# A change to a kernel

A Trainium2 kernel in raw Bass. Each change is traced through the code before it is run; then its result is given, and at the end why.

## The inputs

From the reference program:

~~~python
D_MODEL = 1024
BATCH = 1
SEQ = 256
DEPTH = 2
GRID_W = 64
CTX_LEN = 256
N_MIXERS = 2
NORM_EPS = 1e-6
MLA_HEADS = 16
Q_LORA = 384
KV_LORA = 256
QK_NOPE = 64
QK_ROPE = 32
V_DIM = 64
ROPE_BASE = 10000.0
Q_BLOCK = 128
HY_ORDER = 2
HY_EMB = 33
HY_BANDS = (HY_EMB - 1) // 2
HY_FFN = 64
HY_SHORT = 3
HY_TARGET = 1e-2
HY_FAST_PCT = 0.3
HY_SLOW_PCT = 1.5
PEER_HEADS = 8
PEER_NK = 128
PEER_EXPERTS = PEER_NK * PEER_NK
PEER_DK = 256
PEER_TOPK = 16
PEER_CHUNK = 512
kernel_name = "hybrid_mla_hyena_peer_diffusion_block"
~~~

The reference program's inputs, by name, type and shape:

~~~text
x: float32 [1, 256, 1024]
c: float32 [1, 1024]
ctx: float32 [1, 256, 1024]
c_ctx: float32 [1024]
mod_w: float32 [2, 1024, 6144]
mod_b: float32 [2, 6144]
norm_mix_g: float32 [2, 1024]
norm_ffn_g: float32 [2, 1024]
final_g: float32 [1024]
mla_w_dkv: float32 [1, 1024, 672]
mla_q_norm_g: float32 [1, 384]
mla_w_uq: float32 [1, 384, 1536]
mla_kv_norm_g: float32 [1, 256]
mla_w_ukv: float32 [1, 256, 2048]
mla_w_o: float32 [1, 1024, 1024]
hy_w_in: float32 [1, 1024, 3072]
hy_conv_w: float32 [1, 3, 3072]
hy_conv_b: float32 [1, 3072]
hy_w1: float32 [1, 33, 64]
hy_b1: float32 [1, 64]
hy_w2: float32 [1, 64, 64]
hy_b2: float32 [1, 64]
hy_w3: float32 [1, 64, 64]
hy_b3: float32 [1, 64]
hy_w4: float32 [1, 64, 4096]
hy_sin_freq: float32 [1, 64]
hy_deltas: float32 [1, 2, 1024]
hy_bias: float32 [1, 2, 1024]
hy_w_out: float32 [1, 1024, 1024]
peer_wq: float32 [2, 1024, 2048]
peer_keys: float32 [2, 8, 2, 128, 128]
peer_u: float32 [2, 16384, 1024]
peer_v: float32 [2, 16384, 1024]
~~~

## The kernel

This version passes the check below. Parts that the changes do not touch are left out, as marked.

~~~python
from contextlib import ExitStack, contextmanager
import math
import numpy as np
import concourse.bass as bass
from concourse import mybir
from concourse.alu_op_type import AluOpType as ALU
ACT = mybir.ActivationFunctionType
F32 = mybir.dt.float32
F32R = mybir.dt.float32r
U32 = mybir.dt.uint32
AX = mybir.AxisListType
P = 128
D = 1024
DC = D // P
T = 256
TT = T // P
EPS = 1e-6
HEADS, NOPE, ROPE, VD = 16, 64, 32, 64
QK = NOPE + ROPE
QL, KVL = 384, 256
QC, KC = QL // P, KVL // P
DKV = QC + KC + 1
# ... lines 23 to 25 left out
ORDER, FFN, EMB = 2, 64, 33
RAW, SPLIT = 4, 4
MODS = 6 * DC
SCALE = QK ** -0.5
# ... lines 30 to 42 left out
FIRST = {}
_at = 0
for _n, _w in STREAM:
    FIRST[_n] = _at
# ... lines 47 to 50 left out
FILTER_GROUPS = 2 * ORDER
MOD_BESIDE = (1, 4, 6, 9, 12, 14)
U_TOPK = TT * PH * RAW
U_GATED = U_TOPK + RAW
# ... lines 55 to 60 stand in the diff
    def link(self, ins):
        ins.then_inc(self.sem, 1)
        if self.i is None:
            self.n += 1
            self.eng.wait_ge(self.sem, self.n)
        else:
            self.k += 1
            self.eng.wait_ge(self.sem, self.i * self.per + (self.n + self.k))
# ... lines 69 to 76 left out
def build(nc, a, spectra, out):
    with ExitStack() as ctx:
        def sb(name, shape, dt=F32):
            return ctx.enter_context(nc.sbuf_tensor(name, shape, dt))
        sems = {}
        def sem(name):
            if name not in sems:
                sems[name] = ctx.enter_context(nc.semaphore(name))
            return sems[name]
        x = sb("x", [P, DC, T])
        h_hi = sb("h_hi", [P, DC, T], F32R)
        h_lo = sb("h_lo", [P, DC, T], F32R)
# ... lines 89 to 96 left out
        mod = sb("mod", [P, 2 * MODS])
        modc = sb("modc", [P, 2 * DC])
# ... lines 99 to 101 left out
        gain = sb("gain", [P, 5 * DC])
# ... lines 103 to 107 left out
        ones = sb("ones", [P, P])
        zero = sb("zero", [P, 8])
        rstd = sb("rstd", [P, 512])
        arena_off = (nc.sbuf_base + 31) // 32 * 32
        arena = sb("arena", [P, NK * T])
        ps = ctx.enter_context(nc.psum_tensor("ps", [P, 8, 512], F32))
# ... lines 114 to 127 left out
        def col(name, k, rows=P):
            return cols[0:rows, COLS[name][0] + k:COLS[name][0] + k + 1]
        at = 0
        def take(*shape):
            nonlocal at
            v = cut(at, *shape)
            at += int(np.prod(shape))
            return v
        cx = take(DC, T)
        tmp = take(DC, T)
# ... lines 138 to 141 left out
        lat_flat = take(DKV * 512)
        lat = lat_flat.rearrange("p (a b) -> p a b", a=DKV)
# ... lines 144 to 146 left out
        w_uq = take(QC, HEADS, P)
        v_keys = w_uq.rearrange("p a b c -> p (a b c)")[:, 0:4 * D].rearrange("p (a b) -> p a b", a=4)
        w_uk = take(KC, HEADS // 2, P)
        f_out = w_uq.rearrange("p a b c -> p (a b c)")[:, 4 * D:6 * D].rearrange("p (a b) -> p a b", a=4)
# ... lines 151 to 158 stand in the diff
        rope_c = take(2, T)
        k_heads = take(4, 512)
        c_at = at
        probs = take(2, 512)
        probs_t = take(2, 4, T)
        decay = take(TT, 512)
# ... lines 165 to 183 stand in the diff
        k_both = take(2, TT * ORDER * D)
        k_re, k_im = (k_both[:, part, :].rearrange("p (a b c) -> p a b c", a=TT, b=ORDER) for part in range(2))
        spectra_at = at
        take(8 * D)
        u_re = cut(spectra_at, TT, D)
        u_im = cut(spectra_at + 2 * D, TT, D)
        y_re = cut(spectra_at + 4 * D, TT, D)
        y_im = cut(spectra_at + 6 * D, TT, D)
        tr_z = take(TT, D)
        zz = take(DC, T)
# ... lines 194 to 201 left out
        newton = sb("newton", [P, 2 * T])
# ... lines 203 to 228 left out
        got = sb("got", [P, 8])
# ... lines 230 to 232 left out
        def load_chunk(sp, name, index, n, i=0):
            if n >= RAW:
                sp.wait_ge(sem("w_lo_a_ready"), i * RAW + (n - RAW + 1))
                sp.wait_ge(sem("w_lo_b_ready"), i * RAW + (n - RAW + 1))
            sp.dma_start(raw[:, n % RAW, :], a[name][bass.ds(index, 1), :, :].rearrange("o p n -> p (o n)")).then_inc(raw_sem(n), 16)
        def half_of(n, k):
            return (2 * n + k) % SPLIT, slice(k * D // 2, (k + 1) * D // 2)
        def hi_chunk(act, n, i=0):
            act.wait_ge(raw_sem(n), i * 16 + 16 * (n // RAW + 1))
            for k in range(2):
                s, part = half_of(n, k)
                if 2 * n + k >= SPLIT:
                    act.wait_ge(sem("w_used"), i * 2 * RAW + (2 * n + k - SPLIT + 1))
                act.activation(w_hi[:, s, :], raw[:, n % RAW, part], ACT.Copy).then_inc(sem("w_hi_ready"), 1)
# ... lines 247 to 265 left out
            s = (2 * n + c // 4) % SPLIT
            return w_hi[:, s, (c % 4) * P:(c % 4 + 1) * P], w_lo[:, s, (c % 4) * P:(c % 4 + 1) * P]
# ... lines 268 to 274 stand in the diff
                    pe.wait_ge(sem("w_lo_a_ready"), i * RAW + (n + 1))
                if first == cut_at:
# ... lines 277 to 282 stand in the diff
                        last = pe.matmul(o, wl, rh[:, c, :], start=False, stop=(c == DC - 1))
                if end % (DC // 2) == 0:
                    last.then_inc(sem("w_used"), 1)
# ... lines 286 to 292 stand in the diff
            k = l * MODS + part * DC + c
            return mod[:, k:k + 1]
        @block.sync
        def _(sp):
            def load_mod(k, slot=None, i=None):
                k -= MODS_FIRST
                if i is None:
                    if k >= 2:
                        sp.wait_ge(sem("mod_used"), k - 1)
                    src = a["mod_w"][k]
                else:
                    sp.wait_ge(sem("mod_used"), i * 6 + (k - 1))
                    src = a["mod_w"][bass.ds(i * 6 + k, 1), :, :].rearrange("o p n -> p (o n)")
                sp.dma_start(mod_raw[:, k % 2, :], src).then_inc(sem(f"mod_landed_{k % 2}"), 16)
# ... lines 307 to 311 left out
            sp.dma_start(c_pair[:, :, :], a["c_pair"]).then_inc(sem("c_pair_landed"), 16)
            for j in range(3):
                first, end = PE_GROUPS[j]
                sp.dma_start(pe_places[j], a["mod_first_pe"][:, first:end, :]).then_inc(sem(f"mod_pe_landed_{j}"), 16)
                first, end = DVE_GROUPS[j]
                sp.dma_start(dve_places[j], a["mod_first_dve"][:, first - MODS_PE:end - MODS_PE, :]).then_inc(sem(f"mod_dve_landed_{j}"), 16)
            sp.wait_ge(sem("mod_dve_used"), 1)
            for k in range(DKV):
                load_chunk(sp, "dkv", k, k)
            sp.wait_ge(sem("mod_dve_used"), 2)
# ... lines 322 to 328 left out
            for l in range(2):
# ... lines 330 to 335 left out
                sp.wait_ge(sem("gates_done_0"), 1)
                with sp.Fori(0, NK // 16) as i:
                    for u in range(16):
                        n = n0 + u
                        sp.wait_ge(sem("w_lo_a_ready"), i * 16 + (n - RAW + 1))
                        sp.wait_ge(sem("w_lo_b_ready"), i * 16 + (n - RAW + 1))
                        sp.dma_start(raw[:, n % RAW, :], a["v0"][bass.ds(i * 16 + u, 1), :, :].rearrange("o p n -> p (o n)"))\
                          .then_inc(raw_sem(n), 16)
                        if u in MOD_BESIDE:
# ... lines 345 to 359 stand in the diff
            pool.memset(ones[:, :], 1.0).then_inc(sem("ones_ready"), 1)
            pool.dma_start(cols[:, :], a["cols"]).then_inc(sem("cols_landed"), 16)
            for dst, src in ((zfeat[0:EMB, :], "zfeat"), (w1[0:EMB, :], "w1"), (w23[0:FFN, :], "w23"), (fcol[0:FFN, :], "fcol")):
                pool.dma_start(dst, a[src]).then_inc(sem("mlp_landed"), 16)
# ... lines 364 to 374 left out
            def load_w4(g):
                pool.dma_start(f_w4[0:FFN, g % 2, :, :], a["w4"][:, g // 2, :, g % 2, :]).then_inc(sem(f"w4_landed_{g % 2}"), 16)
# ... lines 377 to 412 left out
        def _(act):
            def square(k, src, dst):
# ... lines 415 to 425 stand in the diff
            act.activation(c_pair_exp[:, :, :], c_pair[:, :, :], ACT.Exp, scale=-1.0).then_inc(sem("c_pair_exp_ready"), 1)
            for k, dst in enumerate((silu, silu_c)):
                act.wait_ge(sem("silu_spread"), k + 1)
                act.activation(dst[:, 0:D], ps[:, 1 + 2 * k:3 + 2 * k, :].rearrange("p a b -> p (a b)"), ACT.Copy).then_inc(sem("silu_ready"), 1)
            act.wait_ge(sem("x_landed"), 16)
            square(0, x[:, :, :], tmp)
            act.wait_ge(sem("cx_landed"), 16)
# ... lines 433 to 460 stand in the diff
                               ACT.Copy).then_inc(sem("q_nope_ready"), 1)
            for k in range(8):
                act.wait_ge(sem("v_ready"), k + 1)
                act.activation(v_keys[:, k // 2, (k % 2) * 512:(k % 2 + 1) * 512], ps[:, 3 + k % 2, :], ACT.Copy)\
# ... lines 465 to 478 left out
            def spectrum_copy(g, j):
# ... lines 480 to 482 left out
                act.activation(f_out[:, j, :], ps[:, 0, :], ACT.Copy).then_inc(sem("kf_copied"), 1)
# ... lines 484 to 490 left out
            def exponentials(u):
# ... lines 492 to 494 left out
                act.activation(probs[:, u % 2, :], ps[:, 2 + u % 2, :], ACT.Exp, bias=smax[:, u % 8:u % 8 + 1],
                               scale=SCALE, accum_out=smax[:, 8 + u % 8:9 + u % 8]).then_inc(sem("exp_ready"), 1)
# ... lines 497 to 503 left out
            def output_copy(hh):
                o = (hh % 2) * VD
                act.wait_ge(sem("o_ready"), hh + 1)
                act.activation(h_hi[o:o + VD, hh // 2, :], ps[0:VD, 6 + hh % 2, 0:T], ACT.Copy).then_inc(sem("o_hi_ready"), 1)
# ... lines 508 to 511 left out
            for u in range(STEPS):
# ... lines 513 to 522 left out
                if j == 3:
                    if p % 2 == 0:
                        magnitudes(p // 2)
                    else:
                        spectrum_copy(p // 2, 3)
# ... lines 528 to 540 stand in the diff
                    multiplied(act, n0 + u, i)
                    act.activation(q_all[:, bass.ds(i * RAW + u, 1), :], ps[:, 4 + u, 0:T].unsqueeze(1), ACT.Copy)\
                       .then_inc(sem(f"q_all_ready_{l}"), 1)
                hi_chunk(act, n0)
                with act.Fori(0, HP // RAW - 1) as i:
                    for u in range(RAW):
                        hi_chunk(act, n0 + u + 1, i)
# ... lines 548 to 592 left out
                for u in range(RAW):
                    if u < RAW - 1:
                        hi_chunk(act, n0 + NK - RAW + u + 1)
                    gelu_beside(GATE_STEPS - 1, u)
                n0 = FIRST[f"v{l}"]
                act.wait_ge(sem(f"gates_done_{l}"), 1)
                with act.Fori(0, NK // RAW) as i:
                    for u in range(RAW):
                        hi_chunk(act, n0 + u, i)
                        act.activation(h_hi[:, u, :], acts[:, bass.ds(i * RAW + u, 1), :].rearrange("p o t -> p (o t)"), ACT.Copy)\
# ... lines 603 to 613 stand in the diff
                if m >= 2:
                    act.wait_ge(sem("conv_done"), m - 1)
                act.activation(pad[:, m % 2, 1:T + 1], ps[:, 4 + m % 4, 0:T], ACT.Copy).then_inc(sem("p_copied"), 1)
            act.wait_ge(sem("pad_ready"), 1)
            for m in range(3 * DC):
                hi_chunk(act, n0 + m)
# ... lines 620 to 622 left out
            for o in range(ORDER):
                for k in range(4):
                    act.wait_ge(sem("z_turned"), 4 * o + k + 1)
                    act.activation(tr_z[:, k // 2, (k % 2) * 512:(k % 2) * 512 + 512], ps[:, 4 + k % 4, :], ACT.Copy)\
# ... lines 627 to 629 left out
                for k in range(8):
                    part, kt, half = k // 4, (k // 2) % 2, k % 2
# ... lines 632 to 655 stand in the diff
                for m in range(first, end):
                    for c in range(DC):
# ... lines 658 to 660 left out
            def network(k):
                if k == 0:
                    pe.wait_ge(sem("mlp_landed"), 16 * 4)
                    w, src = w1[0:EMB, :], zfeat[0:EMB, :]
                else:
                    pe.wait_ge(sem("sin_ready"), k)
                    w, src = w23[0:FFN, (k - 1) * FFN:k * FFN], arg[0:FFN, 2, :]
                pe.matmul(ps[0:FFN, 6, k % 2 * T:(k % 2 + 1) * T], w, src, start=True, stop=True).then_inc(sem("ffn_ready"), 1)
            pe.wait_ge(sem("silu_pair_ready"), 1)
            pe.wait_ge(sem("ident_landed"), 16)
            for k in range(2):
                for c in range(DC):
                    last = pe.matmul(ps[:, 1 + 2 * k + c // 4, (c % 4) * P:(c % 4 + 1) * P], c_pair[:, c, k:k + 1].broadcast_to([P, P]), ident[:, :],
# ... lines 674 to 676 left out
            pe.wait_ge(sem("ones_ready"), 1)
            sums(0, tmp, DC, T)
# ... lines 679 to 695 stand in the diff
            for p in range(HEADS // 2):
                if p >= 2:
                    pe.wait_ge(sem("q_nope_ready"), p - 1)
                    pe.wait_ge(sem("q_rope_ready"), p - 1)
                for j in range(2):
                    for c in range(QC):
                        last = pe.matmul(ps[:, 1 + p % 2, j * T:(j + 1) * T], w_uq[:, c, 2 * p + j, :], cq[:, c, :],
                                         start=(c == 0), stop=(c == QC - 1))
                last.then_inc(sem("q_ready"), 1)
            pe.wait_ge(sem("ckv_ready"), 1)
# ... lines 706 to 738 left out
            def filter_product(g, j):
                if j == 0:
# ... lines 741 to 743 left out
                    else:
                        pe.wait_ge(sem("sin_ready"), 3)
# ... lines 746 to 757 left out
            def filter_spectrum(g, j):
# ... lines 759 to 763 left out
                part, kt = j // 2, j % 2
# ... lines 765 to 784 left out
            for u in range(STEPS):
# ... lines 786 to 792 left out
                if u % 2 == 0 and u:
                    mix(u // 2 - 1)
# ... lines 795 to 811 stand in the diff
                        product(pe, n0 + u, [(ps[:, 4 + u, 0:T], h_hi, h_lo)], i)
                pe.wait_ge(sem("keys_landed"), 16 * (l + 1))
# ... lines 814 to 854 left out
                with pe.Fori(0, NK // RAW) as i:
                    for u in range(RAW):
                        n = n0 + u
                        pe.wait_ge(sem(f"g_lo_ready_{l}"), i * RAW + (u + 1))
                        for k in range(2):
                            pe.wait_ge(sem("w_lo_b_ready" if k else "w_lo_a_ready"), i * RAW + (n + 1))
                            for c in range(4 * k, 4 * k + 4):
                                o = ps[:, c // 2, (c % 2) * T:(c % 2 + 1) * T]
                                wh, wl = block_of(n, c)
                                pe.matmul(o, wh, h_hi[:, u, :], start=False, stop=False, skip_group_check=True)
# ... lines 865 to 879 stand in the diff
                    pe.wait_ge(sem("conv_done"), DC)
                    pe.wait_ge(sem("p_copied"), 3 * DC)
                    src = conv
                else:
                    pe.wait_ge(sem("z_ready"), DC)
                    src = zz
                for k in range(4):
                    for j in range(4):
                        last = pe.transpose(ps[:, 4 + k, j * P:(j + 1) * P], src[:, (k % 2) * 4 + j, (k // 2) * P:(k // 2 + 1) * P], ident[:, :])
                    last.then_inc(sem("z_turned"), 1)
                pe.wait_ge(sem("tr_z_ready"), 4 * (o + 1))
                for k in range(8):
                    part, kt, half = k // 4, (k // 2) % 2, k % 2
# ... lines 893 to 899 left out
                for c in range(DC):
                    if c >= 4:
                        pe.wait_ge(sem("z_ready"), DC * o + c - 3)
                    for k in range(4):
                        part, kt = k // 2, k % 2
# ... lines 905 to 916 stand in the diff
            link = ch.link
            def b_cols(name, k, n):
                return cols[:, COLS[name][0] + k:COLS[name][0] + k + n]
# ... lines 920 to 948 stand in the diff
            dve.tensor_tensor(c_pair[:, :, :], c_pair[:, :, :], c_pair_exp[:, :, :], ALU.mult).then_inc(sem("silu_pair_ready"), 1)
            def network(k):
                r, t1 = arg[0:FFN, 0, :], arg[0:FFN, 1, :]
                dve.wait_ge(sem("mlp_landed"), 16 * 4)
                dve.wait_ge(sem("ffn_ready"), k + 1)
                link(dve.tensor_scalar(r, ps[0:FFN, 6, k % 2 * T:(k % 2 + 1) * T], fcol[0:FFN, k:k + 1], fcol[0:FFN, 3:4], ALU.add, ALU.mult))
                link(dve.tensor_scalar(t1, r, 1 / (2 * math.pi), MAGIC, ALU.mult, ALU.add))
                link(dve.tensor_scalar(t1, t1, MAGIC, None, ALU.subtract))
                for part in (TWO_PI_1, TWO_PI_2, TWO_PI_3):
                    link(dve.scalar_tensor_tensor(out=r, in0=t1, scalar=-part, in1=r, op0=ALU.mult, op1=ALU.add))
                dve.tensor_scalar(r, r, 3.1415925, -3.1415925, ALU.min, ALU.max).then_inc(sem("arg_ready"), 1)
            def dot(k, slot, dst):
                dve.tensor_tensor_reduce(mod_raw[:, slot, :], mod_raw[:, slot, :], silu[:, :], 1.0, 0.0, ALU.mult, ALU.add, dst)\
# ... lines 962 to 967 stand in the diff
                    w = dve_places[j][:, m - first, :]
                    link(dve.tensor_tensor_reduce(junk, w, silu_c, 1.0, 0.0, ALU.mult, ALU.add, modc[:, m:m + 1]))
                    last = dve.tensor_tensor_reduce(w, w, silu[:, :], 1.0, 0.0, ALU.mult, ALU.add, mod[:, m:m + 1])
# ... lines 971 to 975 left out
            dve.tensor_tensor(mod[:, 0:MODS_PE], both[:, :, 0], b_cols("mod_b", 0, MODS_PE), ALU.add)
            dve.tensor_tensor(modc[:, 0:MODS_PE], both[:, :, 1], b_cols("mod_b", 0, MODS_PE), ALU.add)
            late = slice(MODS_PE, MODS_FIRST)
            dve.tensor_tensor(mod[:, late], mod[:, late], b_cols("mod_b", MODS_PE, MODS_FIRST - MODS_PE), ALU.add)
            link(dve.tensor_tensor(modc[:, late], modc[:, late], b_cols("mod_b", MODS_PE, MODS_FIRST - MODS_PE), ALU.add))
# ... lines 981 to 999 stand in the diff
            link(dve.tensor_tensor(rope_c[NOPE:QK, 0, :], lr[NOPE:QK, 0:T], rope[NOPE:QK, :], ALU.mult))
            for s in range(4):
                dve.tensor_tensor(k_heads[NOPE:QK, s, 0:T], rope_s[NOPE:QK, 0, :], rope_c[NOPE:QK, 0, :], ALU.add)
# ... lines 1003 to 1013 left out
            def row_max(u):
# ... lines 1015 to 1019 left out
                dve.tensor_scalar(smax[:, k:k + 1], smax[:, 24 + k:25 + k], -SCALE, None, ALU.mult).then_inc(sem("max_ready"), 1)
            def norm_probs(u):
# ... lines 1022 to 1024 left out
                dve.tensor_scalar(probs[:, u % 2, :], probs[:, u % 2, :], smax[:, 16 + k:17 + k], None, ALU.mult).then_inc(sem("probs_ready"), 1)
            def filter_step(p, j):
                g = p // 2
                if p % 2 == 0:
# ... lines 1029 to 1034 left out
                    dve.tensor_tensor(f_hf[:, mt, fb, :], ps[:, 0, :], decay[:, mt, :], ALU.mult).then_inc(sem("hf_ready"), 1)
# ... lines 1036 to 1038 left out
                elif j == 0:
                    dve.wait_ge(sem("hf_abs_ready"), g + 1)
                    link(dve.tensor_tensor(f_diff, f_hf[:, :, 0, :], f_hf[:, :, 1, :], ALU.subtract))
                    dve.tensor_tensor(f_hf[:, :, 0, :], f_hf[:, :, 0, :], f_hf[:, :, 1, :], ALU.add).then_inc(sem("hf_mixed"), 1)
# ... lines 1043 to 1065 left out
            link(dve.tensor_tensor(mod[:, 2 * DC:MODS], mod[:, 2 * DC:MODS], b_cols("mod_b", 2 * DC, MODS - 2 * DC), ALU.add))
            gain_of(2, mod[:, 4 * DC:5 * DC], "ffn_g", 0)
            def add_residual(m, bank, l, part):
                return dve.scalar_tensor_tensor(out=x[:, m, :], in0=bank, scalar=mod_col(l, part, m), in1=x[:, m, :], op0=ALU.mult, op1=ALU.add)
            def residual(name, l):
                for m in range(DC):
# ... lines 1072 to 1082 stand in the diff
                for v, rest, o, x in rows:
                    dve.max(o[:, 0:8], v)
# ... lines 1085 to 1095 left out
            def retrieval(l):
# ... lines 1097 to 1126 left out
                dve.tensor_copy(got[:, 0:1], fs_one[:, 0:1]).then_inc(sem(f"topk_done_{l}"), 1)
# ... lines 1128 to 1132 left out
                dve.tensor_tensor(fs_v, fs_v, fsum.unsqueeze(2).broadcast_to([P, TT * PH, TOPK]), ALU.mult).then_inc(sem(f"sel_ready_{l}"), 1)
# ... lines 1134 to 1137 left out
                for k, dst in enumerate((sel_i, sel_j)):
                    dve.tensor_copy(dst[:, :], ps[:, k, 0:T]).then_inc(sem(f"gelu_slots_{l}"), 1)
# ... lines 1140 to 1151 left out
                def place_acts(u, i):
                    dve.wait_ge(sem(f"acts_ready_{l}"), i * RAW + (U_GATED + u + 1))
                    some = acts[:, bass.ds(i * RAW + (U_GATED + u), 1), :].rearrange("p o t -> p (o t)")
                    dve.tensor_tensor(some, some, gelu_out[:, u % 2, :], ALU.mult).then_inc(sem(f"gelu_slots_{l}"), 1)
# ... lines 1156 to 1177 left out
                dve.memset(rstd[:, :], 0.0).then_inc(sem(f"zeros_ready_{l}"), 1)
# ... lines 1179 to 1183 left out
                if l == 0:
                    with dve.Fori(0, 8) as i:
                        for u in range(16):
                            lo_chunk(dve, n0 + u, i, 16)
                            g_low(i, u, 16)
                            if u in MOD_BESIDE:
                                m = MOD_BESIDE.index(u)
                                dve.wait_ge(sem(f"mod_landed_{m % 2}"), i * 48 + 16 * ((MODS - MODS_FIRST + m) // 2 + 1))
                                dot(m, m % 2, got[:, m:m + 1])
                        dve.wait_ge(sem("mod_used"), i * 6 + (MODS - MODS_FIRST + 6))
                        dve.tensor_copy(mod[:, bass.ds(i * 6 + MODS, 6)], got[:, 0:6]).then_inc(sem("mod_copied"), 1)
                        dve.wait_ge(sem("mod_copied"), i + 1)
                else:
                    with dve.Fori(0, NK // RAW) as i:
                        for u in range(RAW):
                            lo_chunk(dve, n0 + u, i)
# ... lines 1200 to 1213 stand in the diff
                dve.wait_ge(sem("p_copied"), m + 1)
                b = pad[:, m % 2, :]
                link(dve.tensor_scalar(conv[:, m, :], b[:, 0:T], col("conv_w", m), col("conv_b", m), ALU.mult, ALU.add))
                link(dve.scalar_tensor_tensor(out=conv[:, m, :], in0=b[:, 1:T + 1], scalar=col("conv_w", 3 * DC + m), in1=conv[:, m, :], op0=ALU.mult, op1=ALU.add))
                dve.scalar_tensor_tensor(out=conv[:, m, :], in0=b[:, 2:T + 2], scalar=col("conv_w", 6 * DC + m), in1=conv[:, m, :], op0=ALU.mult, op1=ALU.add)\
# ... lines 1219 to 1221 left out
                if m >= 2:
                    short_conv(m - 2)
# ... lines 1224 to 1229 stand in the diff
                for sign, ka, kb, dst in ((ALU.subtract, k_re, k_im, y_re), (ALU.add, k_im, k_re, y_im)):
                    link(dve.tensor_tensor(ctmp, u_im, kb[:, :, o, :], ALU.mult))
                    link(dve.tensor_tensor(dst, u_re, ka[:, :, o, :], ALU.mult))
                    last = dve.tensor_tensor(dst, dst, ctmp, sign)
                    if dst is y_re:
                        link(last)
                last.then_inc(sem("yf_ready"), 1)
                z = conv if o == 0 else zz
                for c in range(DC):
                    dve.wait_ge(sem("yt_ready"), DC * o + c + 1)
                    t = hrt[:, c % 2, :]
# ... lines 1241 to 1257 stand in the diff
    t = np.arange(T)
    row, colu = (t // 64).astype(f), (t % 64).astype(f)
# ... lines 1260 to 1273 left out
    zfeat = np.concatenate([lin[None, :], np.cos(fr * w), -np.sin(fr * w)], 0).astype(f)
# ... lines 1275 to 1332 left out
~~~

## The check

Each version is built for the chip and then run in the instruction-level simulator with its race detector on. The run must end, and the outputs must be finite and agree with the reference within bounds. A version can fail by a data race, a semaphore race, a deadlock, NaN or inf, wrong values, a read of memory that it has not written, or a refusal by the build. The simulator fills memory that was never written with NaN and refuses most reads of bytes that still belong to an earlier tile.

## Change 1, to the kernel above

~~~diff
--- before.py
+++ after.py
@@ -55,6 +55,9 @@
 VECTOR_BLOCKS, VECTOR_BLOCKS_TOPK, VECTOR_BLOCKS_GATES = 4, 2, 2
 GROUPS = T // 4
 GATE_STEPS = (NK - U_GATED) // RAW
+RENEWED_BY = {"wo": 0, "v0": 1, "wout": 2, "v1": 3}
+EPS_COLUMN = {D: slice(1, 2), QL: slice(2, 3), KVL: slice(3, 4)}
+SQUARES_BEFORE = [0, 1, 2, 3, 4, 4 + DC, 4 + 2 * DC, 4 + 3 * DC]
 class Chain:
     def __init__(self, eng, sem):
         self.eng, self.sem, self.n, self.i, self.per, self.k = eng, sem, 0, None, 0, 0
@@ -151,8 +154,7 @@
         w_uv = take(KC, D)
         f_w4 = w_uv.rearrange("p a (b c) -> p a b c", b=2)
         cq = take(QC, T)
-        zfeat, w1, w23, fcol = (cq.rearrange("p a b -> p (a b)")[:, o:o + n]
-                                for o, n in ((0, T), (T, FFN), (T + FFN, 2 * FFN), (T + 3 * FFN, 4)))
+        zfeat, w1 = (cq.rearrange("p a b -> p (a b)")[:, o:o + n] for o, n in ((0, T), (T, FFN)))
         ckv = take(KC, 512)
         rope = take(T)
         rope_s = take(2, T)
@@ -165,19 +167,21 @@
         smax = take(64)
         delta = take(ORDER, D)
         f_dft = take(2, TT, T)
+        w23 = take(2 * FFN)
+        fcol = take(4)
         arg = take(3, T)
         assert at <= NK * T, at
         c_hi = nc.alloc_sbuf_tensor_at("c_hi", [P, DC, T], F32R, offset=arena_off + 4 * c_at)
         c_lo = nc.alloc_sbuf_tensor_at("c_lo", [P, DC, T], F32R, offset=arena_off + 4 * (c_at + DC * T))
+        tmp_flat = tmp.rearrange("p a b -> p (a b)")
         tmp_c = k_heads.rearrange("p a b -> p (a b)").rearrange("p (a b) -> p a b", a=DC)
         w_uq_flat = w_uq.rearrange("p a b c -> p (a b c)")
         w_uq_chunks = w_uq_flat.rearrange("p (a b) -> p a b", a=6)
         c_chunks = cut(c_at, 4, D)
         pe_places = (w_uq_chunks[:, 0:3, :], w_uq_chunks[:, 3:6, :], c_chunks[:, 0:1, :])
         dve_places = (raw[:, :, :], scut(0, 2, D), c_chunks[:, 1:4, :])
-        squares = probs_t.rearrange("p a b c -> p (a b c)")
-        sq_q = squares[:, 0:QC * T].rearrange("p (a b) -> p a b", a=QC)
-        sq_k = squares[:, QC * T:QC * T + KC * 512].rearrange("p (a b) -> p a b", a=KC)
+        sq_q = tmp[:, 0:QC, :]
+        sq_k = tmp_flat[:, QC * T:QC * T + KC * 512].rearrange("p (a b) -> p a b", a=KC)
         at = 0
         conv = take(3 * DC, T)
         hrt = take(2, T)
@@ -268,7 +272,7 @@
         def spans(cut_at):
             ends = sorted({0, cut_at, DC // 2, DC})
             return list(zip(ends, ends[1:]))
-        def product(pe, n, outs, i=0):
+        def product(pe, n, outs, i=0, fresh=None):
             cut_at = vector_blocks(n)
             for first, end in spans(cut_at):
                 if first == 0:
@@ -277,6 +281,8 @@
                     pe.wait_ge(sem("w_lo_b_ready"), i * RAW + (n + 1))
                 for o, rh, rl in outs:
                     for c in range(first, end):
+                        if fresh is not None:
+                            pe.wait_ge(sem("h_lo_ready"), DC * fresh + c + 1)
                         wh, wl = block_of(n, c)
                         pe.matmul(o, wh, rh[:, c, :], start=(c == 0), stop=False)
                         pe.matmul(o, wh, rl[:, c, :], start=False, stop=False)
@@ -286,7 +292,9 @@
         def multiplied(eng, n, i=0):
             eng.wait_ge(sem("w_used"), i * 2 * RAW + (2 * n + 2))
         def sum_bank(k):
-            return ps[:, 5 if k in (1, 3) else 0, :]
+            return ps[:, {1: 5, 3: 5, 5: 4, 7: 4}.get(k, 0), :]
+        def renewed(eng, name, chunks):
+            eng.wait_ge(sem("x_renewed"), RENEWED_BY[name] * DC + chunks)
         def token_cols(k, width):
             return slice(T, 2 * T) if k == 1 else slice(0, width)
         def mod_col(l, part, c):
@@ -345,15 +353,17 @@
                             load_mod(MODS + MOD_BESIDE.index(u), i=i)
                 for k in range(RAW):
                     load_chunk(sp, "win", k, FIRST["win"] + k)
-                sp.wait_ge(sem("x_ready"), 2)
+                renewed(sp, "v0", 1)
                 sp.dma_start(dft, a["dft"]).then_inc(sem("hyena_landed"), 16)
                 sp.wait_ge(sem("spectra_stored"), 16 * FILTER_GROUPS)
                 sp.dma_start(k_both, spectra.rearrange("p a b c d -> p a (b c d)")).then_inc(sem("hyena_landed"), 16)
                 load_all("win", RAW)
                 load_all("wout")
-            sp.wait_ge(sem("result_ready"), 1)
-            sp.dma_start(out, x[:, :, :]).then_inc(sem("stored"), 16)
-            sp.wait_ge(sem("stored"), 16)
+            for half in range(2):
+                part = slice(half * DC // 2, (half + 1) * DC // 2)
+                sp.wait_ge(sem("result_ready"), half + 1)
+                sp.dma_start(out[:, part, :], x[:, part, :]).then_inc(sem("stored"), 16)
+            sp.wait_ge(sem("stored"), 32)
         @block.gpsimd
         def _(pool):
             pool.dma_start(ident[:, :], a["ident"]).then_inc(sem("ident_landed"), 16)
@@ -415,11 +425,15 @@
                 act.activation(dst, src, ACT.Square).then_inc(sem("square_ready"), 1)
             def root(k, width, features=D):
                 act.wait_ge(sem("sum_ready"), k + 1)
-                act.activation(rstd[:, token_cols(k, width)], sum_bank(k)[:, 0:width], ACT.Sqrt, bias=zero[:, 1:2],
-                               scale=1.0 / features).then_inc(sem("root_ready"), 1)
-            def split(s, src, hi):
-                act.wait_ge(sem("to_split"), s + 1)
-                act.activation(hi[:, :, :], src, ACT.Copy).then_inc(sem("h_hi_ready"), 1)
+                act.activation(rstd[:, token_cols(k, width)], sum_bank(k)[:, 0:width], ACT.Sqrt, bias=zero[:, EPS_COLUMN[features]],
+                               scale=1.0).then_inc(sem("root_ready"), 1)
+            def square_chunk(name, c):
+                renewed(act, name, c + 1)
+                act.activation(tmp[:, c, :], x[:, c, :], ACT.Square).then_inc(sem("square_ready"), 1)
+            def split(s, t, shift, hi):
+                for c in range(DC):
+                    act.wait_ge(sem("to_split"), DC * (s - (s > 4)) + c + 1)
+                    act.activation(hi[:, c, :], t[:, c, :], ACT.Identity, bias=shift(c)).then_inc(sem("h_hi_ready"), 1)
             act.dma_start(x[:, :, :], a["x"]).then_inc(sem("x_landed"), 16)
             act.dma_start(cx, a["ctx"]).then_inc(sem("cx_landed"), 16)
             act.wait_ge(sem("c_pair_landed"), 16)
@@ -433,28 +447,35 @@
             square(1, cx, tmp_c)
             root(0, T)
             root(1, T)
-            split(0, tmp, h_hi)
-            split(1, tmp_c, c_hi)
+            split(0, tmp, lambda c: mod[:, c:c + 1], h_hi)
             def lat_copy(m):
                 multiplied(act, m)
                 last = act.activation(lat[:, m, 0:T], ps[:, 1 + m % 2, 0:T], ACT.Copy)
                 if m >= QC:
                     last = act.activation(lat[:, m, T:2 * T], ps[:, 3 + m % 2, 0:T], ACT.Copy)
                 last.then_inc(sem("lat_ready"), 1)
+            def sine(k):
+                act.wait_ge(sem("arg_ready"), k + 1)
+                act.activation(arg[0:FFN, 2, :], arg[0:FFN, 0, :], ACT.Sin).then_inc(sem("sin_ready"), 1)
             for m in range(DKV):
                 hi_chunk(act, m)
                 if m:
                     lat_copy(m - 1)
-                if m % 2:
-                    act.wait_ge(sem("arg_ready"), m // 2 + 1)
-                    act.activation(arg[0:FFN, 2, :], arg[0:FFN, 0, :], ACT.Sin).then_inc(sem("sin_ready"), 1)
+                if m == 1:
+                    split(1, tmp_c, lambda c: modc[:, c:c + 1], c_hi)
+                if m == QC:
+                    act.wait_ge(sem("lat_ready"), QC)
+                    square(2, lat[:, 0:QC, 0:T], sq_q)
+                if m == QC + KC:
+                    act.wait_ge(sem("lat_ready"), QC + KC)
+                    square(3, lat[:, QC:QC + KC, :], sq_k)
+                if m in (1, 3):
+                    sine(m // 2)
             lat_copy(DKV - 1)
-            act.wait_ge(sem("lat_ready"), DKV)
-            square(2, lat[:, 0:QC, 0:T], sq_q)
-            square(3, lat[:, QC:QC + KC, :], sq_k)
             root(2, T, QL)
             act.wait_ge(sem("cq_ready"), 1)
             root(3, 512, KVL)
+            sine(2)
             for p in range(HEADS // 2):
                 act.wait_ge(sem("q_ready"), p + 1)
                 act.activation(q_heads[0:NOPE, 2 * p:2 * p + 2, :], ps[0:NOPE, 1 + p % 2, :].rearrange("p (a b) -> p a b", a=2),
@@ -528,13 +549,15 @@
                         if p + 1 < HEADS // 2:
                             decays((p + 1) // 2)
             output_copy(HEADS - 1)
-            for m in range(DC):
-                hi_chunk(act, FIRST["wo"] + m)
-            def input_norm(k, s, residual):
-                act.wait_ge(sem("x_ready"), residual)
-                square(k, x[:, :, :], tmp)
-                root(k, T)
-                split(s, tmp, h_hi)
+            def residual(name):
+                for m in range(DC):
+                    hi_chunk(act, FIRST[name] + m)
+                    if m >= 2:
+                        square_chunk(name, m - 2)
+                for m in range(DC - 2, DC):
+                    square_chunk(name, m)
+                root({"wo": 4, "wout": 6}[name], T)
+            residual("wo")
             def retrieval(l):
                 n0 = FIRST[f"wq{l}"]
                 def q_copy(i, u):
@@ -603,11 +626,14 @@
                            .then_inc(sem(f"g_hi_ready_{l}"), 1)
             def load_keys(l):
                 act.dma_start(keys, a["keys"][l]).then_inc(sem("keys_landed"), 16)
-            input_norm(4, 2, 1)
             load_keys(0)
+            split(2, tmp, lambda c: mod_col(0, 3, c), h_hi)
             act.wait_ge(sem("spectra_stored"), 16 * FILTER_GROUPS)
             retrieval(0)
-            input_norm(5, 3, 2)
+            for c in range(DC):
+                square_chunk("v0", c)
+            root(5, T)
+            split(3, tmp, lambda c: mod_col(1, 0, c), h_hi)
             n0 = FIRST["win"]
             def p_copy(m):
                 multiplied(act, n0 + m)
@@ -632,24 +658,28 @@
                     act.wait_ge(sem("uf_ready"), 8 * o + k + 1)
                     act.activation((u_re, u_im)[part][:, kt, half * 512:half * 512 + 512], ps[:, k % 4, :], ACT.Copy)\
                        .then_inc(sem("uf_copied"), 1)
-            split(4, zz, h_hi)
-            for m in range(DC):
-                hi_chunk(act, FIRST["wout"] + m)
-            input_norm(6, 5, 3)
+            for c in range(DC):
+                act.wait_ge(sem("z_ready"), DC * (ORDER - 1) + c + 1)
+                act.activation(h_hi[:, c, :], zz[:, c, :], ACT.Copy).then_inc(sem("h_hi_ready"), 1)
+            residual("wout")
             load_keys(1)
+            split(5, tmp, lambda c: mod_col(1, 3, c), h_hi)
             retrieval(1)
-            act.wait_ge(sem("x_ready"), 4)
-            square(7, x[:, :, :], tmp)
+            for c in range(DC):
+                square_chunk("v1", c)
             root(7, T)
         @block.tensor
         def _(pe):
             def sums(k, src, chunks, width):
-                pe.wait_ge(sem("square_ready"), k + 1)
-                if k > 1:
-                    pe.wait_ge(sem("root_ready"), k)
+                pe.wait_ge(sem("square_ready"), SQUARES_BEFORE[k] + 1)
                 for c in range(chunks):
                     last = pe.matmul(sum_bank(k)[:, 0:width], ones[:, :], src[:, c, :], start=(c == 0), stop=(c == chunks - 1))
                 last.then_inc(sem("sum_ready"), 1)
+            def sum_chunk(k, c):
+                pe.wait_ge(sem("square_ready"), SQUARES_BEFORE[k] + c + 1)
+                add = pe.matmul(sum_bank(k)[:, 0:T], ones[:, :], tmp[:, c, :], start=(c == 0), stop=(c == DC - 1))
+                if c == DC - 1:
+                    add.then_inc(sem("sum_ready"), 1)
             def first_mods(j):
                 pe.wait_ge(sem(f"mod_pe_landed_{j}"), 16)
                 first, end = PE_GROUPS[j]
@@ -679,17 +709,19 @@
             first_mods(1)
             sums(1, tmp_c, DC, T)
             first_mods(2)
-            pe.wait_ge(sem("h_lo_ready"), 2)
             for m in range(DKV):
-                if m % 2 == 0:
-                    network(m // 2)
+                if m in (0, 3, 5):
+                    network({0: 0, 3: 1, 5: 2}[m])
                 if m >= 2:
                     pe.wait_ge(sem("lat_ready"), m - 1)
                 outs = [(ps[:, 1 + m % 2, 0:T], h_hi, h_lo)]
+                if m == QC:
+                    pe.wait_ge(sem("h_lo_ready"), 2 * DC)
                 if m >= QC:
                     outs.append((ps[:, 3 + m % 2, 0:T], c_hi, c_lo))
-                product(pe, m, outs)
-            sums(2, sq_q, QC, T)
+                product(pe, m, outs, fresh=0 if m == 0 else None)
+                if m == QC + 1:
+                    sums(2, sq_q, QC, T)
             sums(3, sq_k, KC, 512)
             pe.wait_ge(sem("attn_landed"), 64)
             pe.wait_ge(sem("cq_ready"), 1)
@@ -795,17 +827,21 @@
                 if p % 2 and j == 3:
                     filter_spectrum(p // 2, 3)
             mix(HEADS - 1)
-            def residual_products(name):
+            def residual_products(name, k, fresh=None):
                 for m in range(DC):
                     if m >= 2:
-                        pe.wait_ge(sem(f"{name}_added"), m - 1)
-                    product(pe, FIRST[name] + m, [(ps[:, 1 + m % 2, 0:T], h_hi, h_lo)])
+                        renewed(pe, name, m - 1)
+                    product(pe, FIRST[name] + m, [(ps[:, 1 + m % 2, 0:T], h_hi, h_lo)], fresh=fresh if m == 0 else None)
+                    if m >= 2:
+                        sum_chunk(k, m - 2)
+                for m in range(DC - 2, DC):
+                    sum_chunk(k, m)
             pe.wait_ge(sem("o_lo_ready"), HEADS)
-            residual_products("wo")
+            residual_products("wo", 4)
             def retrieval(l):
                 n0 = FIRST[f"wq{l}"]
                 for u in range(RAW):
-                    product(pe, n0 + u, [(ps[:, 4 + u, 0:T], h_hi, h_lo)])
+                    product(pe, n0 + u, [(ps[:, 4 + u, 0:T], h_hi, h_lo)], fresh=(2, 5)[l] if u == 0 else None)
                 with pe.Fori(1, HP // RAW) as i:
                     for u in range(RAW):
                         pe.wait_ge(sem(f"q_all_ready_{l}"), i * RAW + (u + 1 - RAW))
@@ -865,15 +901,13 @@
                                 pe.matmul(o, wh, h_lo[:, u, :], start=False, stop=False, skip_group_check=True)
                                 last = pe.matmul(o, wl, h_hi[:, u, :], start=False, stop=False, skip_group_check=True)
                             last.then_inc(sem("w_used"), 1)
-            sums(4, tmp, DC, T)
-            pe.wait_ge(sem("h_lo_ready"), 3)
             retrieval(0)
-            sums(5, tmp, DC, T)
-            pe.wait_ge(sem("h_lo_ready"), 4)
+            for c in range(DC):
+                sum_chunk(5, c)
             for m in range(3 * DC):
                 if m >= 4:
                     pe.wait_ge(sem("p_copied"), m - 3)
-                product(pe, FIRST["win"] + m, [(ps[:, 4 + m % 4, 0:T], h_hi, h_lo)])
+                product(pe, FIRST["win"] + m, [(ps[:, 4 + m % 4, 0:T], h_hi, h_lo)], fresh=3 if m == 0 else None)
             for o in range(ORDER):
                 if o == 0:
                     pe.wait_ge(sem("hyena_landed"), 32)
@@ -905,12 +939,10 @@
                         last = pe.matmul(ps[:, 4 + c % 4, 0:T], (y_re, y_im)[part][:, kt, c * P:(c + 1) * P], dft[:, 2 + part, kt, :],
                                          start=(k == 0), stop=(k == 3))
                     last.then_inc(sem("yt_ready"), 1)
-            pe.wait_ge(sem("h_lo_ready"), 5)
-            residual_products("wout")
-            sums(6, tmp, DC, T)
-            pe.wait_ge(sem("h_lo_ready"), 6)
+            residual_products("wout", 6, fresh=4)
             retrieval(1)
-            sums(7, tmp, DC, T)
+            for c in range(DC):
+                sum_chunk(7, c)
         @block.vector
         def _(dve):
             ch = Chain(dve, sem("dve_chain"))
@@ -920,29 +952,36 @@
             def gain_of(g, m, name, k):
                 link(dve.scalar_tensor_tensor(out=gain[:, g * DC:(g + 1) * DC], in0=m, scalar=1.0, in1=b_cols(name, k, DC),
                                               op0=ALU.add, op1=ALU.mult))
-            def normalise(k, src, dst, width, chunks, features=D):
+            def root(k, width, features=D):
+                part = token_cols(k, width)
+                r, e, total = rstd[:, part], newton[:, part], sum_bank(k)[:, 0:width]
                 dve.wait_ge(sem("root_ready"), k + 1)
-                part = token_cols(k, width)
-                r, e = rstd[:, part], newton[:, part]
                 link(dve.reciprocal(r, r))
                 link(dve.tensor_tensor(e, r, r, ALU.mult))
-                total = sum_bank(k)[:, 0:width]
-                link(dve.scalar_tensor_tensor(out=total, in0=total, scalar=features * EPS, in1=e, op0=ALU.add, op1=ALU.mult))
-                link(dve.tensor_scalar(e, total, -0.5 / features, 1.5, ALU.mult, ALU.add))
+                link(dve.scalar_tensor_tensor(out=e, in0=total, scalar=features * EPS, in1=e, op0=ALU.add, op1=ALU.mult))
+                scale = math.sqrt(features)
+                link(dve.tensor_scalar(e, e, -0.5 * scale, 1.5 * scale, ALU.mult, ALU.add))
                 link(dve.tensor_tensor(r, r, e, ALU.mult))
-                link(dve.tensor_tensor(dst, src, rstd[:, part].unsqueeze(1).broadcast_to([P, chunks, width]), ALU.mult))
+            def normalise(k, src, dst, width, name):
+                for c in range(src.shape[1]):
+                    last = dve.scalar_tensor_tensor(out=dst[:, c, :], in0=src[:, c, :], scalar=col(name, c), in1=rstd[:, 0:width],
+                                                    op0=ALU.mult, op1=ALU.mult)
+                return last
             def modulated(k, s, src, g, shift, hi, lo, t=tmp):
-                normalise(k, src, t, T, DC)
+                def scaled(c):
+                    dve.scalar_tensor_tensor(out=t[:, c, :], in0=src[:, c, :], scalar=gain[:, g * DC + c:g * DC + c + 1],
+                                             in1=rstd[:, token_cols(k, T)], op0=ALU.mult, op1=ALU.mult).then_inc(sem("to_split"), 1)
+                scaled(0)
                 for c in range(DC):
-                    last = dve.tensor_scalar(t[:, c, :], t[:, c, :], gain[:, g * DC + c:g * DC + c + 1], shift(c), ALU.mult, ALU.add)
-                last.then_inc(sem("to_split"), 1)
-                dve.wait_ge(sem("to_split"), s + 1)
-                low(s, t, hi, lo)
-            def low(s, src, hi, lo):
-                dve.wait_ge(sem("h_hi_ready"), s + 1)
-                dve.tensor_tensor(lo[:, :, :], src, hi[:, :, :], ALU.subtract).then_inc(sem("h_lo_ready"), 1)
+                    if c + 1 < DC:
+                        scaled(c + 1)
+                    dve.wait_ge(sem("h_hi_ready"), DC * s + c + 1)
+                    dve.scalar_tensor_tensor(out=lo[:, c, :], in0=t[:, c, :], scalar=shift(c), in1=hi[:, c, :],
+                                             op0=ALU.add, op1=ALU.subtract).then_inc(sem("h_lo_ready"), 1)
             link(dve.memset(zero[:, :], 0.0))
-            link(dve.memset(zero[:, 1:2], EPS))
+            for features, column in EPS_COLUMN.items():
+                last = dve.memset(zero[:, column], features * EPS)
+            link(last)
             dve.wait_ge(sem("c_pair_exp_ready"), 1)
             link(dve.tensor_scalar(c_pair_exp[:, :, :], c_pair_exp[:, :, :], 1.0, None, ALU.add))
             link(dve.reciprocal(c_pair_exp[:, :, :], c_pair_exp[:, :, :]))
@@ -962,6 +1001,9 @@
                    .then_inc(sem("mod_used"), 1)
             dve.wait_ge(sem("silu_ready"), 2)
             for j in range(3):
+                if j == 2:
+                    root(0, T)
+                    root(1, T)
                 dve.wait_ge(sem(f"mod_dve_landed_{j}"), 16)
                 first, end = DVE_GROUPS[j]
                 for m in range(first, end):
@@ -981,19 +1023,17 @@
             gain_of(0, mod[:, DC:2 * DC], "mix_g", 0)
             gain_of(1, modc[:, DC:2 * DC], "mix_g", 0)
             modulated(0, 0, x[:, :, :], 0, lambda c: mod[:, c:c + 1], h_hi, h_lo)
-            modulated(1, 1, cx, 1, lambda c: modc[:, c:c + 1], c_hi, c_lo, tmp_c)
             for m in range(DKV):
                 lo_chunk(dve, m)
-                if m % 2:
+                if m == 1:
+                    modulated(1, 1, cx, 1, lambda c: modc[:, c:c + 1], c_hi, c_lo, tmp_c)
+                if m in (1, 3):
                     network(m // 2)
-            normalise(2, lat[:, 0:QC, 0:T], cq, T, QC, QL)
-            for c in range(QC):
-                last = dve.tensor_scalar(cq[:, c, :], cq[:, c, :], col("q_g", c), None, ALU.mult)
-            last.then_inc(sem("cq_ready"), 1)
-            normalise(3, lat[:, QC:QC + KC, :], ckv, 512, KC, KVL)
-            for c in range(KC):
-                last = dve.tensor_scalar(ckv[:, c, :], ckv[:, c, :], col("kv_g", c), None, ALU.mult)
-            last.then_inc(sem("ckv_ready"), 1)
+            root(2, T, QL)
+            normalise(2, lat[:, 0:QC, 0:T], cq, T, "q_g").then_inc(sem("cq_ready"), 1)
+            network(2)
+            root(3, 512, KVL)
+            normalise(3, lat[:, QC:QC + KC, :], ckv, 512, "kv_g").then_inc(sem("ckv_ready"), 1)
             dve.wait_ge(sem("attn_landed"), 64)
             lr = lat[:, DKV - 1, :]
             link(dve.tensor_tensor(rope_s[NOPE:QK, 0, :], lr[QK:P, 0:T], rope[QK:P, :], ALU.mult))
@@ -1072,11 +1112,11 @@
                     lo_chunk(dve, FIRST[name] + m)
                     if m:
                         multiplied(dve, FIRST[name] + m - 1)
-                        add_residual(m - 1, ps[:, 1 + (m - 1) % 2, 0:T], l, 2).then_inc(sem(f"{name}_added"), 1)
+                        add_residual(m - 1, ps[:, 1 + (m - 1) % 2, 0:T], l, 2).then_inc(sem("x_renewed"), 1)
                 multiplied(dve, FIRST[name] + DC - 1)
-                add_residual(DC - 1, ps[:, 1 + (DC - 1) % 2, 0:T], l, 2).then_inc(sem("x_ready"), 1)
+                add_residual(DC - 1, ps[:, 1 + (DC - 1) % 2, 0:T], l, 2).then_inc(sem("x_renewed"), 1)
             residual("wo", 0)
-            dve.wait_ge(sem("x_ready"), 1)
+            root(4, T)
             modulated(4, 2, x[:, :, :], 2, lambda c: mod_col(0, 3, c), h_hi, h_lo)
             def top16(rows):
                 dve.drain()
@@ -1200,14 +1240,13 @@
                             g_low(i, u, RAW)
                 multiplied(dve, n0 + NK - 1)
                 for c in range(DC):
-                    last = add_residual(c, ps[:, c // 2, (c % 2) * T:(c % 2 + 1) * T], l, 5)
-                last.then_inc(sem("x_ready"), 1)
-                dve.wait_ge(sem("x_ready"), 2 + 2 * l)
+                    add_residual(c, ps[:, c // 2, (c % 2) * T:(c % 2 + 1) * T], l, 5).then_inc(sem("x_renewed"), 1)
             retrieval(0)
             link(dve.tensor_tensor(mod[:, MODS:2 * MODS], mod[:, MODS:2 * MODS], b_cols("mod_b", MODS, MODS), ALU.add))
             gain_of(3, mod[:, MODS + DC:MODS + 2 * DC], "mix_g", DC)
             gain_of(4, mod[:, MODS + 4 * DC:MODS + 5 * DC], "ffn_g", DC)
             dve.memset(pad[:, :, :], 0.0).then_inc(sem("pad_ready"), 1)
+            root(5, T)
             modulated(5, 3, x[:, :, :], 3, lambda c: mod_col(1, 0, c), h_hi, h_lo)
             n0 = FIRST["win"]
             def short_conv(m):
@@ -1224,6 +1263,9 @@
             short_conv(3 * DC - 2)
             short_conv(3 * DC - 1)
             dve.wait_ge(sem("conv_done"), 3 * DC)
+            def z_low(c):
+                dve.wait_ge(sem("h_hi_ready"), 4 * DC + c + 1)
+                dve.tensor_tensor(h_lo[:, c, :], zz[:, c, :], h_hi[:, c, :], ALU.subtract).then_inc(sem("h_lo_ready"), 1)
             dve.wait_ge(sem("hyena_landed"), 32)
             for o in range(ORDER):
                 dve.wait_ge(sem("uf_copied"), 8 * (o + 1))
@@ -1241,17 +1283,20 @@
                     link(dve.tensor_scalar(t, z[:, c, :], col("hy_bias", o * DC + c), None, ALU.mult))
                     link(dve.scalar_tensor_tensor(out=t, in0=ps[:, 4 + c % 4, 0:T], scalar=inv_norm[:, o * DC + c:o * DC + c + 1], in1=t, op0=ALU.mult, op1=ALU.add))
                     dve.tensor_tensor(zz[:, c, :], t, conv[:, DC * (o + 1) + c, :], ALU.mult).then_inc(sem("z_ready"), 1)
+                    if o == ORDER - 1 and c:
+                        z_low(c - 1)
                 dve.wait_ge(sem("z_ready"), DC * (o + 1))
-            dve.tensor_copy(got[:, 0:1], zz[:, 0, 0:1]).then_inc(sem("to_split"), 1)
-            low(4, zz, h_hi, h_lo)
+            z_low(DC - 1)
             residual("wout", 1)
-            dve.wait_ge(sem("x_ready"), 3)
+            root(6, T)
             modulated(6, 5, x[:, :, :], 4, lambda c: mod_col(1, 3, c), h_hi, h_lo)
             retrieval(1)
-            normalise(7, x[:, :, :], x[:, :, :], T, DC)
+            root(7, T)
             for c in range(DC):
-                last = dve.tensor_scalar(x[:, c, :], x[:, c, :], col("final_g", c), None, ALU.mult)
-            last.then_inc(sem("result_ready"), 1)
+                last = dve.scalar_tensor_tensor(out=x[:, c, :], in0=x[:, c, :], scalar=col("final_g", c), in1=rstd[:, 0:T],
+                                                op0=ALU.mult, op1=ALU.mult)
+                if c % (DC // 2) == DC // 2 - 1:
+                    last.then_inc(sem("result_ready"), 1)
 def tables():
     f = np.float32
     inv = (10000.0 ** (-np.arange(ROPE // 4, dtype=f) / f(ROPE // 4))).astype(f)
~~~

### Trace

1. The diff, in its order.
- Constants: `RENEWED_BY`, `EPS_COLUMN`, `SQUARES_BEFORE`.
- Arena: `w23` and `fcol` leave `cq` for new places before `arg`, which moves 132 words. `sq_q`, `sq_k` move from `probs_t` into `tmp`.
- `product` gains per-chunk waits on `h_lo_ready`. `sum_bank` puts k=5,7 in bank 4. `renewed` waits on `x_renewed`.
- SP: the `dft` load waits for the first v0 add; the result is stored in two halves.
- ACT: Sqrt with bias features*EPS, per-chunk squares, per-chunk `split` with Identity and bias, `sine` at m=1, 3 and after `root(3)`; `residual` interleaves squares; `load_keys` precedes `split`.
- PE: `sums` loses the `root_ready` wait, `sum_chunk` is new, networks move to m=0,3,5, `sums(2)` to m=4.
- DVE: `root` split from `normalise`, `modulated` per chunk, second one at m=1, `network(2)` after `cq`; `z_low` in the last Hyena order; final scale in place.

2. Arithmetic of `root`. ACT gives sqrt(S+F*EPS); DVE takes r=1/that, e=r*r, e=(S+F*EPS)*e, e=sqrt(F)*(1.5-0.5e), r=r*e. The result is sqrt(F)/sqrt(S+F*EPS) = 1/sqrt(S/F+EPS). The PSUM sum is now read only, a single PSUM input beside SBUF `e`. Columns 1, 2, 3 of `zero` hold the three constants, inside 8. ACT reads them after `silu_spread`, which PE reaches only after DVE's `silu_pair_ready`, later than the memsets. Correct values.

3. Counts. `to_split`: modulated s=0,1,2,3,5 give 8 each; the waits use 8*(s-(s>4)), so s=5 starts at 32, matching four earlier calls. `h_hi_ready` and `h_lo_ready` have six groups, s=4 supplied by the `zz` loop and `z_low`, so s=5 starts at 40. `square_ready`: 4 whole squares, then groups at 4, 12, 20, 28, as in `SQUARES_BEFORE`. `x_renewed`: wo 0, v0 8, wout 16, v1 24, matching the DVE call order. Each is incremented by one engine only.

4. The per-chunk `modulated`. `scaled(0)`, then `scaled(1)`, then a wait for `h_hi_ready` 8s+1, then lo[0]. ACT chunk 0 needs `to_split` 1 only, so there is no cycle; at c=7 no further scaled is issued and ACT already has 8. Is DVE's own read of t ordered after its write? The h_hi wait passes through ACT, which waited for that chunk's `to_split`: yes. The Trainium skill warns that the DRAIN does not make same-engine read-after-write safe; `root` and `gain_of` end in `link`, so rstd and gain are covered. hi=round(t+shift), lo=(t+shift)-hi is the old split.

5. The first loop, for deadlock.
- PE m=0: `network(0)`, then product(0) by chunk. ACT m=1: hi_chunk(1), lat_copy(0), `split(1)`. DVE m=1: lo_chunk(1), then `modulated(1)`; it needs only ACT, which needs product(0), whose lo chunk came at m=0. Then `network(0)` gives `arg_ready` 1 and ACT `sine(0)`.
- m=2: product(2) needs lo_chunk(2), after DVE's network(0): available.
- m=3: PE `network(1)` needs `sin_ready` 1; product(3) needs `h_lo_ready` 16, both met. ACT runs lat_copy(2), `square(2)`, `sine(1)`; DVE supplies `arg_ready` 2 after PE's `ffn_ready` 2.
- m=4: `sums(2)` needs `square_ready` 3, done at ACT m=3. m=5: `network(2)` needs `sin_ready` 2.
- Tail: ACT root(2), then waits `cq_ready`; DVE root(2), normalise, network(2), root(3). ACT root(3) precedes `sine(2)`, and DVE's network(2) does not need ACT there. No cycle.

6. Does `square(2)` into `tmp` overtake readers of `tmp`? DVE's last read is lo[7] of modulated(0). ACT passed `to_split` 16 in `split(1)`, increments DVE issued after that read; DVE is FIFO by the Trainium skill's vector and queue statements, and the passing design relies on completion in that order. The h_hi handshakes of modulated(1) come later still. `sq_k` spans words 768 to 1792 of 2048. Closed.

7. Banks without the `root_ready` waits. `sums(2)` reuses bank 0: PE has consumed `h_lo_ready` 8, issued after DVE root(0). `sums(3)` reuses bank 5: PE waited `h_lo_ready` 16, after root(1). q products in bank 2 need lat_copy(5) done: PE waits `cq_ready`, DVE waited `root_ready` 3, ACT raised that after lat_copy(5). DVE `network(2)` reads bank 6 before `ckv_ready`, while PE writes only banks 1 and 2. The mod bank is in unseen lines, but ACT already read banks 0 and 5 beside `first_mods`, so the new DVE reads name no new bank. The Trainium skill's collision rule (by bank and quadrant) is met.

8. Places of `w23`, `fcol`, `arg`. `cq` is now written before `network(2)`, which still needs `w23` and `fcol`; that is why they move. zfeat and w1 serve only network(0). c_hi and c_lo take 4096 words at `c_at`, exactly probs 1024 + probs_t 2048 + decay 1024, so they end before smax. Printed takes sum to 30660 of 32768 words with the new 132; lines 138-141 and 144-146 are left out, so the total cannot be formed and nothing is rested on it.

9. wo. PE m waits `renewed` m-1, so add m-2 has freed bank 1+m%2. ACT m: hi_chunk(m) before square(m-2); DVE iteration m-1 made that add. Last trip: m=7 products, sum_chunk(5), then 6, and 7 after the closing add; ACT squares 6 and 7, root(4). No wait points forward. Bank 0 is separate from products in 1 and 2; its earlier ACT copies precede ACT's squares. h_hi is rewritten only after root(4), whose `sum_ready` follows the last product on PE.

10. v0 and v1. Residual sums sit in banks 0 to 3 while DVE adds; PE's squares go to bank 4, so no shared bank. Could ACT's writes to `tmp` hit activations still in the arena? The first `x_renewed` of v0 follows `multiplied(dve, n0 + NK - 1)`, hence all products and the copies feeding them. The same increment covers the earlier `dft` and `k_both` loads. DVE no longer waits for its own adds, but root(5) waits `root_ready` 6, which ACT reaches after squaring all eight chunks.

11. Hyena end. `tmp` lies on conv chunks 8 to 15. In order 0 DVE reads those; in order 1 it reads 16 to 23; wout squares start after `x_renewed` 17, later. `z_low(c-1)` waits `h_hi_ready` 32+c; ACT needs `z_ready` 8+c, already given. z_low(7) closes after the loop. PE then waits per chunk with fresh=4.

12. Keys and result. `load_keys(1)` follows the wout squares, so all Hyena readers are done. `result_ready` rises at c=3 and c=7; SP stores slices 0:4 and 4:8 and waits 32 for both. x is overwritten after root(7), past ACT's reads. Hidden waits on removed names cannot be seen.

13. Weighing: no fault found. The riskiest new access is the square into `tmp` while modulated(0) may still read it, closed by `act.wait_ge(sem("to_split"), DC * (s - (s > 4)) + c + 1)` in `split(1)`. The remaining doubt is the arena total and unseen waits. The forecast is a pass.

Verdict before the run: it passes the check (chance of passing: 80 in 100).

### Result

The version passed the check.

## Why change 1 passed

A near version failed with a data race:

~~~text
RaceCondition: Single-core race (core 0)
READ(arena) without proper synchronization with prior op WRITE(arena) which is Activation instruction #34, but this READ is only synchronized with Activation instructions through #33.
Prior Instruction I-1218 : ACT Activation wait:S[w_used]>=4 out=[dt.float32@arena_set+6656:[[32768, 128], [1, 256]]] in=[dt.float32@ps_set+1024:[[4096, 128], [1, 256]], 0, 1, 0] func=ActivationFunctionType.Copy  update:S[lat_ready]++1
Current Instruction I-1226 : ACT Activation out=[dt.float32@arena_set+2048:[[32768, 128], [1, 768]]] in=[dt.float32@arena_set+6144:[[32768, 128], [512, 3], [1, 256]], 0, 1, 0] func=ActivationFunctionType.Square  update:S[square_ready]++1
~~~

From that version to this one:

~~~diff
--- before.py
+++ after.py
@@ -155,6 +155,5 @@
         f_w4 = w_uv.rearrange("p a (b c) -> p a b c", b=2)
         cq = take(QC, T)
-        zfeat, w1, w23, fcol = (cq.rearrange("p a b -> p (a b)")[:, o:o + n]
-                                for o, n in ((0, T), (T, FFN), (T + FFN, 2 * FFN), (T + 3 * FFN, 4)))
+        zfeat, w1 = (cq.rearrange("p a b -> p (a b)")[:, o:o + n] for o, n in ((0, T), (T, FFN)))
         ckv = take(KC, 512)
         rope = take(T)
@@ -169,4 +168,6 @@
         delta = take(ORDER, D)
         f_dft = take(2, TT, T)
+        w23 = take(2 * FFN)
+        fcol = take(4)
         arg = take(3, T)
         assert at <= NK * T, at
@@ -464,6 +465,8 @@
                     split(1, tmp_c, lambda c: modc[:, c:c + 1], c_hi)
                 if m == QC:
+                    act.wait_ge(sem("lat_ready"), QC)
                     square(2, lat[:, 0:QC, 0:T], sq_q)
                 if m == QC + KC:
+                    act.wait_ge(sem("lat_ready"), QC + KC)
                     square(3, lat[:, QC:QC + KC, :], sq_k)
                 if m in (1, 3):
@@ -471,4 +474,5 @@
             lat_copy(DKV - 1)
             root(2, T, QL)
+            act.wait_ge(sem("cq_ready"), 1)
             root(3, 512, KVL)
             sine(2)
~~~

The easiest place to break is the move of `square(2, ...)` and `square(3, ...)` into the `DKV` loop. ACT now squares `lat` soon after its own copies wrote it. The old single wait `act.wait_ge(sem("lat_ready"), DKV)` is gone.

The near version squared with no wait in its place. Its message names the pair. I-1218 is `lat_copy(1)`: it waits `w_used` >= 4 = 2*1+2, reads `ps` at 1024 (bank 2) and writes 256 words at arena 6656. I-1226 is `square(2)`: it reads three runs of 256 words, 512 apart, from 6144, so its second run is exactly 6656. Both are ACT instructions, and issue order did not count as synchronisation.

This version puts `act.wait_ge(sem("lat_ready"), QC)` before `square(2)`. At m=3 `lat_copy(0)` to `lat_copy(2)` have been issued, so count 3 is reachable and covers all three chunks. `act.wait_ge(sem("lat_ready"), QC + KC)` does the same at m=5 with count 5; the near version lacked that wait too, but its message names only the first pair.

The deciding rule comes from the message: issue order does not synchronise a same-engine read with the write; it needs a wait that covers the write or an explicit drain. The Trainium skill's VectorE page agrees in kind; its measurements are of DVE pairs and a ScalarE accumulator output, not this pair.

On a chip. No chip run of this version is shown, and a pass in the simulator leaves that open.

The trace in hindsight. The forecast was right, but no step closes the place where the near version failed. Step 5 lists "ACT runs lat_copy(2), `square(2)`" only for deadlock, and no step mentions `lat_ready` before the squares. Step 13 names the write into `tmp` as riskiest; the near run shows the read of `lat`.

False, step 7: "PE writes only banks 1 and 2" before `ckv_ready`. `sums(3)` writes bank 5 and may still run then; `network(2)` reads bank 6, so it is harmless.

Step 6 leans on FIFO and the passing design. Printed lines close it: `product(0)` waits `h_lo_ready` 8 before `w_used`, which `lat_copy(0)` awaits.

Step 8's 30660 recounts. The message puts `lat` at 6144, not 4096, so hidden takes add 2048, giving at least 32708 of 32768; the pass settles the assert. Step 8 is false for `w23`: PE's `network(2)` reads it before `product(5)`, which `lat_copy(5)` awaits ahead of ACT's `root(2)`, so before `cq` is written. Only `fcol`, read by DVE's `network(2)`, is still needed after that write.

To carry over. When a change moves an instruction into a loop beside the same engine's writes of its input, check that a semaphore wait on those writes moves with it, with a count already issued at that trip.
